# A change to a kernel

A Trainium2 kernel in raw Bass. Each change is traced through the code before it is run; then its result is given, and at the end why.

## The inputs

From the reference program:

~~~python
D_MODEL = 1024
BATCH = 1
SEQ = 256
DEPTH = 2
M_HEADS = 4
M_HEAD_DIM = 256
M_WIDTH = M_HEADS * M_HEAD_DIM
M_CHUNK = 128
CONV_WIDTH = 5
ATT_SLOTS = 8
ATT_HEAD_DIM = 64
ATT_PATTERNS = ((128, 1), (512, 4), (2048, 16))
N_PATTERNS = 3
ATT_HEADS = ATT_SLOTS * N_PATTERNS
ATT_WIDTH = ATT_HEADS * ATT_HEAD_DIM
ATT_OUT = ATT_SLOTS * ATT_HEAD_DIM
D_FF = -(-8 * D_MODEL // (3 * 256)) * 256
DN_ALPHA = (2 * DEPTH) ** 0.25
DN_BETA = (8 * DEPTH) ** -0.25
LN_EPS = 1e-5
NEG = -1e30
IN_SECTIONS = (2 * M_WIDTH, M_WIDTH, M_WIDTH, 4 * M_HEADS, 3 * ATT_WIDTH, 2 * D_MODEL)
N_IN = sum(IN_SECTIONS)
SSM_HEAD_DIM = 64
SSM_HEADS = D_MODEL // SSM_HEAD_DIM
SSM_WIDTH = SSM_HEADS * SSM_HEAD_DIM
SSM_GROUPS = 2
SSM_STATE = 128
SSM_CONV = 7
SSM_CHUNK = 128
ATTN_HEAD_DIM = 64
ATTN_HEADS = D_MODEL // ATTN_HEAD_DIM
ATTN_KV_HEADS = ATTN_HEADS // 4
ATTN_WIDTH = ATTN_HEADS * ATTN_HEAD_DIM
KV_WIDTH = ATTN_KV_HEADS * ATTN_HEAD_DIM
WINDOW = 128
ATTN_BLOCK = 128
def setup_inputs(seed=0):
    out = dict(first_inputs(seed))
    for name, value in second_inputs(seed + 1).items():
        if name != "x":
            out[name + "_2"] = value
    return out
def setup_inputs(seed=0):
    import zlib
    import numpy as np
    out = dict(_drawn_inputs(seed))
    spreads = {}
    factors = {'conv_w': 3.649,
     'conv_b': 64.0,
     'gn_w': 32.603,
     'b_ada': 3.549,
     'conv_b_2': 3.745,
     'attn_sink_2': 8.0,
     'ffn_conv_b_2': 8.0}
    for name, (base, spread) in spreads.items():
        noise = np.random.default_rng([zlib.crc32(name.encode()), seed]).standard_normal(out[name].shape)
        drawn = base * np.exp(spread * noise) if base else spread * noise
        out[name] = __import__('jax').numpy.asarray(drawn.astype(out[name].dtype))
    for name, factor in factors.items():
        out[name] = (out[name] * factor).astype(out[name].dtype)
    return out
~~~

## The kernel

This version passes the check below. Parts that the changes do not touch are left out, as marked.

~~~python
from contextlib import ExitStack
import math
import numpy as np
import concourse.bass as bass
from concourse import mybir
F32 = mybir.dt.float32
F32R = mybir.dt.float32r
ACT = mybir.ActivationFunctionType
ALU = mybir.AluOpType
AX = mybir.AxisListType.X
P = 128
T = 256
TT = T // P
D = 1024
KT = D // P
# ... lines 16 to 19 left out
FT = FF // P
FP = FT // 2
# ... lines 22 to 24 left out
SLOTS, AD = 8, 64
PATTERNS = ((128, 1), (512, 4), (2048, 16))
NPAT = len(PATTERNS)
ALPHA = (2 * DEPTH) ** 0.25
LN_EPS = 1e-5
RING = 3
SPLIT = 2
# ... lines 32 to 38 stand in the diff
V_CB = V_CW + TAPS1 * 2 * KT
V_GN = V_CB + 2 * KT
V_LN1G, V_LN1B, V_LN2G, V_LN2B = (V_GN + KT * n for n in range(1, 5))
V_END = V_LN2B + KT
def slope(pattern, slot):
    return float(np.exp2(-8.0 * (pattern * SLOTS + slot + 1) / (NPAT * SLOTS)))
# ... lines 45 to 49 left out
def interleave(cover, steps):
# ... lines 51 to 54 left out
        out += steps[done:want]
        done = want
# ... lines 57 to 68 stand in the diff
    plan += interleave(interleave(qkv, ml), ada[:KT])
    plan += interleave(interleave(late, att), ada[KT:3 * KT // 2])
    plan += [("wa", i) for i in range(4)] + [("wb", i) for i in range(2)]
    plan += [("wo", i) for i in range(4)] + [("ln", 0), ("u", 1)]
    for i in range(FP + 1):
        if i < FP:
            plan += [("w1", i), ("w3", i)]
        if i >= 1:
            plan += [("w2", i - 1)]
# ... lines 78 to 93 left out
def first_block(nc, ctx, A, hT, k):
    def sb(name, shape, dtype=F32):
        return ctx.enter_context(nc.sbuf_tensor(name, shape, dtype))
    def sem(name):
        return ctx.enter_context(nc.semaphore(name))
    ones_d, ones_m, ones1, ident, eps, one = k["ones_d"], k["ones_m"], k["ones1"], k["ident"], k["eps"], k["one"]
    PB, MB = k["PB"], k["MB"]
# ... lines 101 to 111 left out
    rstd = sb("rstd", [P, T])
    lnv = sb("lnv", [P, T])
# ... lines 114 to 121 left out
    den = sb("den", [P, ABUF])
    rden = sb("rden", [P, ABUF])
    area = -(-nc.sbuf_base // 64) * 64
    ctx.enter_context(nc.sbuf_tensor("area1", [P, (106 * KB + 64) // 4], F32))
    def place(name, shape, at, dtype=F32):
# ... lines 127 to 132 left out
    vA = place("vA", [P, TT, NPAT * SLOTS * AD], 40)
# ... lines 134 to 152 left out
    S = place("S", [P, ABUF, 2 * T], 76)
    PT = place("PT", [P, 2 * T], 90)
    o_hi = place("o_hi", [P, SLOTS // 2, T], 82, F32R)
    o_lo = place("o_lo", [P, SLOTS // 2, T], 86, F32R)
    hm = place("hm", [P, KT, T], 92)
    hf = place("hf", [P, 2, T], 92)
    sq = place("sq", [P, KT, T], 92)
# ... lines 160 to 165 stand in the diff
    s_used = sem("weights_used")
    s_hi = sem("weights_rounded")
# ... lines 168 to 176 left out
    s_oh = sem("attention_output_rounded")
# ... lines 178 to 223 left out
    s_hn = sem("branch_a_ready")
    s_qkv = sem("attention_qkv_ready")
# ... lines 226 to 232 stand in the diff
    s_o = sem("attention_output_ready")
    s_mix = sem("mixture_ready")
# ... lines 235 to 270 left out
    def subtract(eng, step, half):
        eng.wait_ge(s_hi, 2 * MAIN1.index(step) + half + 1)
        eng.tensor_tensor(part(w_lo, step, half), raw_half(step, half), part(w_hi, step, half).bitcast(F32),
                          ALU.subtract).then_inc(s_lo_pool if by_pool(step, half) else s_lo_dve, 1)
    def regrouped(ap):
        return ap.rearrange("p (a j b) -> p j a b", j=2, b=2)
    PIECES = [(0, 0, 0, T), (0, 1, P, T), (1, 0, 0, P), (1, 1, 0, T)]
    PLACE = [0, T, T + P, 2 * T]
    with nc.Block() as block:
        @block.sync
        def _(sp):
# ... lines 282 to 299 left out
        def _(pe):
# ... lines 301 to 317 left out
            def project(step, x):
                out = bank(step)
                for half in range(2):
                    hi, lo = (w.rearrange("p (k n) -> p k n", k=KT) for w in split(step, half))
# ... lines 322 to 325 left out
            def project_tokens(step, x):
# ... lines 327 to 329 left out
                hi, lo = (w[:, slot, :].rearrange("p (h k n) -> p k h n", h=2, k=KT) for w in (w_hi, w_lo))
# ... lines 331 to 336 left out
            def attention_scores(l, n):
                pair, j, odd = n // 4, n // 2 % 2, n % 2
                U = 2 * SLOTS * l + n
                if U >= 2:
                    pe.wait_ge(s_am, U - 1)
                lo = AD * odd
                qt = qkA[lo:lo + AD, :, j * P:(j + 1) * P]
                out = MB[n % 2]
                for g in range(NPAT):
                    f = g * SLOTS // 2 + pair
                    keys = qkA[lo:lo + AD, 12 + f, :] if g == 0 else qkA[lo:lo + AD, 12 + f, j * P:(j + 1) * P]
                    at, width = (0, T) if g == 0 else (T + (g - 1) * P, P)
                    m = pe.matmul(out[:, at:at + width], qt[:, f, :], keys, start=True, stop=True)
# ... lines 350 to 356 stand in the diff
                    m = pe.transpose(MB[2][:, b * P:(b + 1) * P], S[:, n % ABUF, b * P:(b + 1) * P], ident[:])
                m.then_inc(s_at, 1)
            def attention_values(l, n):
# ... lines 360 to 373 stand in the diff
                    pe.wait_ge(s_gw_lo, l + 1)
                    for tt in range(TT):
# ... lines 376 to 420 left out
                elif kind == "ml_norm":
                    pe.wait_ge(s_mp, N + 1)
                    for d, order in ((0, (0, 1)), (1, (3, 2))):
                        for n, piece in enumerate(order):
                            _, _, t0, t1 = PIECES[piece]
# ... lines 426 to 444 left out
                    m.then_inc(s_mmean if kind == "ml_mean" else s_mvar, 1)
                elif kind == "att":
# ... lines 447 to 455 stand in the diff
                elif kind == "wa":
                    pe.wait_ge(s_hn, l + 1)
                    project(step, (hm_hi, hm_lo))
                elif kind == "wb":
                    pe.wait_ge(s_o, SLOTS * l + SLOTS)
                    for half in range(2):
                        hi, lo = (w.rearrange("p (n k m) -> p n k m", n=2, k=4) for w in split(step, half))
                        for n in range(2):
                            for kt in range(4):
                                m = product(MB[2 * i + half][:, n * T:(n + 1) * T], (hi[:, n, kt, :], lo[:, n, kt, :]),
# ... lines 466 to 483 left out
                elif kind == "w2":
                    pe.wait_ge(s_hid, N + 1)
                    for kt in range(2):
                        hi, lo = split(step, kt)
# ... lines 488 to 495 left out
        def _(act):
            steps = [0]
            def link(ins):
                steps[0] += 1
                ins.then_inc(s_act, 1)
                act.wait_ge(s_act, steps[0])
# ... lines 502 to 504 left out
            def round_weights(n):
# ... lines 506 to 510 left out
                for half in range(2):
                    if n >= SPLIT:
                        act.wait_ge(s_used, 2 * (n - SPLIT) + half + 1)
                    act.activation(part(w_hi, step, half), raw_half(step, half), ACT.Copy).then_inc(s_hi, 1)
            for step in PLAN1:
# ... lines 516 to 519 left out
                if kind == "u":
# ... lines 521 to 528 left out
                    if i == 0:
                        act.activation(wgate_hi[:], wgate[:, l], ACT.Copy).then_inc(s_gw_hi, 1)
                        act.activation(one4, one[0:MH, 0:1].to_broadcast([MH, T]), ACT.Copy).then_inc(s_one, 1)
# ... lines 532 to 537 left out
                elif kind == "qk":
# ... lines 539 to 541 left out
                    act.activation(zc[:, i % 2, :, pad:pad + T], PB[b][:].rearrange("p (a t) -> p a t", a=2),
                                   ACT.Copy).then_inc(s_zc, 1)
                    act.wait_ge(s_cacc, N + 1)
                    act.activation(cth[:], cacc[:], ACT.Tanh, scale=0.5).then_inc(s_cth, 1)
                elif kind == "v":
                    b = result(step)
                    act.activation(vM[:, :, i * T:(i + 1) * T], PB[b][:].rearrange("p (a t) -> p a t", a=2),
                                   ACT.Copy).then_inc(s_v, 1)
                elif kind in ("aq", "ak", "av"):
                    b = result(step)
                    n = {"aq": 0, "ak": 6, "av": 12}[kind] + i
                    if kind == "av":
                        act.activation(vA[:, :, i * T:(i + 1) * T], PB[b][:].rearrange("p (a t) -> p a t", a=2),
                                       ACT.Copy).then_inc(s_qkv, 1)
                    else:
                        for half in range(2):
                            dst = qkA[:, 2 * n + half, :].rearrange("p (j a b) -> p j a b", j=2, b=2)
# ... lines 559 to 572 left out
                elif kind == "ml_values":
                    act.wait_ge(s_mv, N + 1)
                    act.activation(hm[:, 2 * i:2 * i + 2, :], MB[0][:].rearrange("p (a t) -> p a t", a=2),
                                   ACT.Copy).then_inc(s_hm, 1)
# ... lines 577 to 585 left out
                elif kind in ("o", "gbr"):
# ... lines 587 to 592 left out
                    if kind == "gbr" and i == 0:
                        act.wait_ge(s_hp, l + 1)
                        act.activation(hm_hi[:], hm[:], ACT.Copy).then_inc(s_hh, 1)
                elif kind == "att":
                    b = i % ABUF
                    if TURN <= i < 2 * SLOTS + TURN:
                        n = i - TURN
                        U = 2 * SLOTS * l + n
                        act.wait_ge(s_at, U + 1)
# ... lines 602 to 616 stand in the diff
                elif kind == "ln":
                    for n in range(2):
# ... lines 619 to 622 left out
                    link(act.activation(lnv[:], NB[i][1][:, 0:T], ACT.Ln, bias=eps[:, 0:1]))
                    act.activation(rstd[:], lnv[:], ACT.Exp, scale=-0.5).then_inc(s_rstd, 1)
                elif kind == "wb" and i == 1:
# ... lines 626 to 629 left out
                elif kind == "w3":
                    act.wait_ge(s_hf, N + 1)
                    act.activation(hid_hi[:, 2 * i:2 * i + 2, :], hf[:], ACT.Copy).then_inc(s_hidh, 1)
# ... lines 633 to 639 left out
        def _(dve):
            steps = [0]
            def link(ins):
                steps[0] += 1
                ins.then_inc(s_dve, 1)
                dve.wait_ge(s_dve, steps[0])
# ... lines 646 to 669 left out
            def halves(ap):
                return ap.rearrange("p (a t) -> p a t", a=2)
            link(dve.memset(zc[:], 0.0))
            for step in PLAN1:
# ... lines 674 to 791 left out
                elif kind in ("o", "gbr"):
# ... lines 793 to 805 left out
                        dve.tensor_tensor(hm[:], hm[:], og[:], ALU.mult).then_inc(s_hp, 1)
                    if kind == "gbr" and i == 0:
                        dve.wait_ge(s_hh, l + 1)
                        dve.tensor_tensor(hm_lo[:], hm[:], hm_hi[:].bitcast(F32), ALU.subtract).then_inc(s_hn, 1)
                elif kind == "att":
                    if i < 2 * SLOTS:
                        b = i % ABUF
                        pair, j, odd = i // 4, i // 2 % 2, i % 2
                        slot = 2 * pair + odd
                        dve.wait_ge(s_asc, 2 * SLOTS * l + i + 1)
                        if i >= ABUF:
                            dve.wait_ge(s_at, 2 * SLOTS * l + i - ABUF + 1)
                        for g in range(NPAT):
                            at, width = (0, T) if g == 0 else (T + (g - 1) * P, P)
                            table = j * T if g == 0 else 2 * T + (g - 1) * P
                            ins = dve.scalar_tensor_tensor(
                                out=S[:, b, at:at + width], in0=dist[:, table:table + width],
                                scalar=-slope(g, slot), in1=MB[i % 2][:, at:at + width], op0=ALU.mult, op1=ALU.add)
                        link(ins)
                        dve.tensor_reduce(mx[:, b:b + 1], S[:, b, :], AX, ALU.max).then_inc(s_am, 1)
# ... lines 826 to 840 stand in the diff
                    dve.tensor_tensor(mix[:, 2 * i:2 * i + 2, :], halves(PB[b][:]), gab[:, 2 * i:2 * i + 2, :],
                                      ALU.mult).then_inc(s_mix, 1)
                    dve.wait_ge(s_mix, 6 * l + i + 1)
                elif kind == "wb":
                    dve.wait_ge(s_used, done(step))
                    for n in range(2):
                        f = 4 * i + 2 * n
                        link(dve.tensor_tensor(sth[n][:], halves(MB[2 * i + n][:]), gab[:, KT + f:KT + f + 2, :], ALU.mult))
# ... lines 849 to 851 left out
                    if i == 1:
                        for n in range(2):
                            quad = slice(4 * n, 4 * n + 4)
                            dve.wait_ge(s_mh, 2 * l + n + 1)
                            dve.tensor_tensor(mix_lo[:, quad, :], mix[:, quad, :], mix_hi[:, quad, :].bitcast(F32),
                                              ALU.subtract).then_inc(s_ml, 1)
# ... lines 858 to 865 left out
                elif kind == "ln":
                    if i == 1:
                        dve.wait_ge(s_used, done(("w2", FP * l + FP - 1)))
# ... lines 869 to 874 left out
                    for n in range(2):
                        part = slice(4 * n, 4 * n + 4)
                        mean = NB[i][0][:, 0:T].rearrange("p (o t) -> p o t", o=1).to_broadcast([P, 4, T])
                        dve.tensor_tensor(cen[:, part, :], hT[:, part, :], mean, ALU.subtract).then_inc(s_cen, 1)
# ... lines 879 to 887 left out
                elif kind == "w3":
# ... lines 889 to 892 left out
                    dve.tensor_tensor(hf[:], sth[i % 2][:], halves(PB[b][:]), ALU.mult).then_inc(s_hf, 1)
                    dve.wait_ge(s_hf, N + 1)
                    dve.wait_ge(s_hidh, N + 1)
                    dve.tensor_tensor(hid_lo[:, 2 * i:2 * i + 2, :], hf[:], hid_hi[:, 2 * i:2 * i + 2, :].bitcast(F32),
                                      ALU.subtract).then_inc(s_hid, 1)
                    dve.wait_ge(s_hid, N + 1)
        @block.gpsimd
        def _(pool):
# ... lines 901 to 907 left out
    with nc.Block() as block:
        @block.gpsimd
        def _(pool):
            for s in own:
                pool.sem_clear(s)
SH, SP, SG, SN = 16, 64, 2, 128
TAPS2, TAPS_FF = 7, 3
XBC = 12
AH, KV = 16, 4
# ... lines 917 to 924 left out
V2_N2 = V2_SN + KT
V2_FW = V2_N2 + KT
# ... lines 927 to 935 stand in the diff
    plan += [("xbc", i) for i in range(1, 4)]
# ... lines 937 to 943 stand in the diff
    plan += [("rms", 1)]
    for i in range(FP + 1):
        if i < FP:
# ... lines 947 to 950 left out
WEIGHTED2 = ("xbc", "ak2", "av2", "aq2", "z", "wo2", "wg", "wu", "wd")
# ... lines 952 to 957 left out
def second_block(nc, ctx, A, hT, k):
    def sb(name, shape, dtype=F32):
        return ctx.enter_context(nc.sbuf_tensor(name, shape, dtype))
    def sem(name):
        return ctx.enter_context(nc.semaphore(name))
    ones_d, ones_g, ident, eps, one = k["ones_d"], k["ones_m"], k["ident"], k["eps"], k["one"]
    PB, MB = k["PB"], k["MB"]
# ... lines 965 to 974 left out
    rstd = sb("rstd2", [P, T])
    lnv = sb("lnv2", [P, T])
# ... lines 977 to 984 left out
    band = sb("band", [P, AH, 3 * P])
    mx = sb("mx2", [P, ABUF, 2])
# ... lines 987 to 992 stand in the diff
        return nc.alloc_sbuf_tensor_at(name, shape, dtype, offset=area + at * KB)
# ... lines 994 to 997 left out
    W = place("W2", [P, ABUF, 3 * T], 37)
# ... lines 999 to 1006 left out
    vA = place("vA2", [P, TT, KV * 64], 78)
# ... lines 1008 to 1011 left out
    o_hi = place("o2_hi", [P, KT, T], 26, F32R)
    o_lo = place("o2_lo", [P, KT, T], 34, F32R)
    S = place("S2", [P, ABUF, 2, T], 42)
    PT = place("PT2", [P, 4, P], 48)
# ... lines 1016 to 1021 left out
    with nc.Block() as block:
        @block.vector
        def _(dve):
# ... lines 1025 to 1037 left out
    s_oh = sem("att2_output_rounded")
# ... lines 1039 to 1083 left out
    s_v = sem("values_ready")
    s_q = sem("queries_ready")
# ... lines 1086 to 1092 stand in the diff
    s_o = sem("att2_output_ready")
    s_zf = sem("ff_conv_input_ready")
# ... lines 1095 to 1100 left out
    PIECES = [(0, 0, 0, T), (0, 1, P, T), (1, 0, 0, P), (1, 1, 0, T)]
# ... lines 1102 to 1122 left out
    def subtract(eng, step, half):
        eng.wait_ge(s_hi, 2 * CHUNKS2.index(step) + half + 1)
        eng.tensor_tensor(part(w_lo, step, half), raw_half(step, half), part(w_hi, step, half).bitcast(F32),
                          ALU.subtract).then_inc(s_lo_pool if by_pool(step, half) else s_lo_dve, 1)
# ... lines 1127 to 1134 left out
    def unit(n):
        return n // 4, n // 2 % 2, n % 2
    with nc.Block() as block:
        @block.sync
        def _(sp):
# ... lines 1140 to 1143 left out
            for c in range(len(CHUNKS2)):
# ... lines 1145 to 1150 left out
                if CHUNKS2[c][0] == "wg" and CHUNKS2[c][1] in [FP * l + 2 for l in range(DEPTH - 1)]:
                    sp.wait_ge(s_o, SH // 2 * (CHUNKS2[c][1] // FP + 1))
# ... lines 1153 to 1157 left out
        def _(pe):
# ... lines 1159 to 1175 left out
            def project(step, x):
                out = bank(step)
                for half in range(2):
                    hi, lo = (w.rearrange("p (k n) -> p k n", k=KT) for w in split(step, half))
# ... lines 1180 to 1183 left out
            def accumulate(step, banks, x, tile, first, last):
                for kt in range(2):
                    hi, lo = split(step, kt)
# ... lines 1187 to 1192 left out
            def attention_scores(l, n):
                kv, j, odd = unit(n)
                U = SH * l + n
# ... lines 1196 to 1199 left out
                if U >= 2:
                    pe.wait_ge(s_am, U - 1)
                lo = 64 * odd
                for a in range(2):
                    m = pe.matmul(MB[n % 2][:, a * T:(a + 1) * T], qT[lo:lo + 64, 2 * kv + a, j * P:(j + 1) * P],
                                  kT[lo:lo + 64, kv, :], start=True, stop=True)
# ... lines 1206 to 1212 stand in the diff
                    m = pe.transpose(MB[2][:, b * P:(b + 1) * P], S[:, n % ABUF, b // 2, b % 2 * P:(b % 2 + 1) * P], ident[:])
                m.then_inc(s_at, 1)
            def attention_values(l, n):
# ... lines 1216 to 1228 stand in the diff
                    for kt in range(KT):
                        if kt % 4 == 0:
# ... lines 1231 to 1258 left out
                elif kind == "av2":
# ... lines 1260 to 1262 left out
                    hi, lo = (w[:, slot, :].rearrange("p (h k n) -> p k h n", h=2, k=KT) for w in (w_hi, w_lo))
# ... lines 1264 to 1286 left out
                elif kind == "ssd":
# ... lines 1288 to 1295 left out
                    if i >= VALUES:
# ... lines 1297 to 1300 left out
                        for s, at in ((0, PLACE[0]), (1, PLACE[3])):
                            m = pe.matmul(MB[2 + h // 2 % 2][64 * (h % 2):64 * (h % 2) + 64, 0:T],
                                          xtok[:, s, h * SP:(h + 1) * SP], W[:, h % ABUF, at:at + T],
                                          start=s == 0, stop=s == 1)
                        m.then_inc(s_y, 1)
                elif kind == "ssd_norm":
# ... lines 1307 to 1310 left out
                                          start=n == 0, stop=n == 3)
                    m.then_inc(s_yvar, 1)
# ... lines 1313 to 1321 stand in the diff
                elif kind == "wo2":
                    if i in (0, 2):
                        pe.wait_ge(s_yn, 2 * l + i // 2 + 1)
                    if i >= 4:
                        pe.wait_ge(s_o, KT * l + 2 * (i - 4) + 2)
                    accumulate(step, PB, (y_hi, y_lo) if i < 4 else (o_hi, o_lo), 2 * (i % 4), i == 0, i == 7)
# ... lines 1328 to 1334 left out
        def _(act):
            steps = [0]
            def link(ins):
                steps[0] += 1
                ins.then_inc(s_act, 1)
                act.wait_ge(s_act, steps[0])
# ... lines 1341 to 1343 left out
            def round_weights(n):
# ... lines 1345 to 1347 left out
                for half in range(2):
                    if n >= SPLIT:
                        act.wait_ge(s_used, 2 * (n - SPLIT) + half + 1)
                    act.activation(part(w_hi, CHUNKS2[n], half), raw_half(CHUNKS2[n], half), ACT.Copy).then_inc(s_hi, 1)
            def halves(ap):
                return ap.rearrange("p (a t) -> p a t", a=2)
            for step in PLAN2:
# ... lines 1355 to 1358 left out
                if kind == "rms":
# ... lines 1360 to 1365 left out
                    act.activation(rstd[:], lnv[:], ACT.Exp, scale=-0.5).then_inc(s_rstd, 1)
# ... lines 1367 to 1374 left out
                    if i == 0:
                        act.activation(wdt_hi[:], wdt[:, l], ACT.Copy).then_inc(s_dw_hi, 1)
# ... lines 1377 to 1382 left out
                elif kind == "xbc":
# ... lines 1384 to 1386 left out
                    act.activation(zc[:, n % 2, :, pad:pad + T], halves(PB[b][:]), ACT.Copy).then_inc(s_zc, 1)
# ... lines 1388 to 1397 left out
                elif kind == "av2":
                    b = result(step)
                    act.activation(vA[:], halves(PB[b][:]), ACT.Copy).then_inc(s_v, 1)
                elif kind == "aq2":
                    b = result(step)
                    dst = qT[:, 2 * i:2 * i + 2, :].rearrange("p a (j t) -> p (a j) t", t=P)[:, :, ::-1]
                    act.activation(dst, PB[b][:].rearrange("p (a t) -> p a t", t=P), ACT.Copy, scale=0.125)\
                       .then_inc(s_q, 1)
                elif kind == "z":
# ... lines 1407 to 1409 left out
                    act.activation(sth[i % 2][:], halves(PB[b][:]), ACT.Tanh, scale=0.5).then_inc(s_zth, 1)
# ... lines 1411 to 1414 left out
                elif kind == "ssd":
                    if i < SH:
                        act.wait_ge(s_ex, SH * l + i + 1)
                        act.activation(W[:, i % ABUF, :], W[:, i % ABUF, :], ACT.Exp).then_inc(s_ee, 1)
# ... lines 1419 to 1421 left out
                elif kind == "ssd_norm":
                    act.wait_ge(s_yvar, l + 1)
                    link(act.activation(grs[:], halves(PB[0][:]), ACT.Ln, bias=eps[:, 0:1]))
                    act.activation(grs[:], grs[:], ACT.Exp, scale=-0.5).then_inc(s_yrs, 1)
                    for n in range(2):
                        act.wait_ge(s_yf, 2 * l + n + 1)
                        act.activation(y_hi[:, 4 * n:4 * n + 4, :], yT[:, 4 * n:4 * n + 4, :], ACT.Copy)\
                           .then_inc(s_yh, 1)
                elif kind == "att2":
                    b = i % ABUF
                    if TURN <= i < SH + TURN:
                        n = i - TURN
                        act.wait_ge(s_at, SH * l + n + 1)
# ... lines 1435 to 1448 stand in the diff
                                                 bias=nmx[:, b, odd:odd + 1], accum_out=den[:, b, odd:odd + 1])
                        ins.then_inc(s_ae, 1)
                elif kind == "wg":
# ... lines 1452 to 1454 left out
                    act.activation(zf[:, i % 2, :, padf:padf + T], halves(PB[b][:]), ACT.Copy).then_inc(s_zf, 1)
                elif kind == "wu":
# ... lines 1457 to 1459 left out
                    act.activation(hid_hi[:, 2 * i:2 * i + 2, :], hf[:], ACT.Copy).then_inc(s_hidh, 1)
        @block.vector
        def _(dve):
            steps = [0]
            def link(ins):
                steps[0] += 1
                ins.then_inc(s_dve, 1)
                dve.wait_ge(s_dve, steps[0])
            def halves(ap):
                return ap.rearrange("p (a t) -> p a t", a=2)
# ... lines 1470 to 1492 left out
            for step in PLAN2:
# ... lines 1494 to 1497 left out
                if kind == "rms":
# ... lines 1499 to 1505 left out
                    for n in range(2):
                        quad = slice(4 * n, 4 * n + 4)
                        dve.wait_ge(s_uh, 2 * N + n + 1)
                        dve.tensor_tensor(u_lo[:, quad, :], uf[:, quad, :], u_hi[:, quad, :].bitcast(F32),
                                          ALU.subtract).then_inc(s_u, 1)
# ... lines 1511 to 1557 left out
                elif kind == "z":
                    dve.wait_ge(s_zth, N + 1)
                    b = turn(step)
                    dve.scalar_tensor_tensor(out=zs[:, 2 * i:2 * i + 2, :], in0=sth[i % 2][:], scalar=1.0,
                                             in1=halves(PB[b][:]), op0=ALU.add, op1=ALU.mult).then_inc(s_zs, 1)
                elif kind == "ssd":
                    if i < SH:
                        dve.wait_ge(s_bc, SH * l + i + 1)
                        if i >= ABUF:
                            dve.wait_ge(s_y, SH * l + i - ABUF + 1)
# ... lines 1568 to 1584 left out
                    if i > VALUES and i % 2 == 0:
                        pair = (i - 4) // 2
                        dve.wait_ge(s_y, SH * l + 2 * pair + 2)
                        dve.scalar_tensor_tensor(out=yT[:, pair, :], in0=xbc[:, pair, :], scalar=column(l, V2_D + pair),
                                                 in1=MB[2 + pair % 2][:, 0:T], op0=ALU.mult, op1=ALU.add).then_inc(s_yT, 1)
# ... lines 1590 to 1595 left out
                elif kind == "ssd_norm":
# ... lines 1597 to 1603 left out
                    for n in range(2):
                        quad = slice(4 * n, 4 * n + 4)
                        dve.wait_ge(s_yh, 2 * l + n + 1)
                        dve.tensor_tensor(y_lo[:, quad, :], yT[:, quad, :], y_hi[:, quad, :].bitcast(F32),
                                          ALU.subtract).then_inc(s_yn, 1)
                elif kind == "att2":
                    if i < SH:
                        (kv, j, odd), b = unit(i), i % ABUF
                        h = 4 * kv + odd
                        dve.wait_ge(s_asc, SH * l + i + 1)
                        if i == 0:
                            dve.wait_ge(s_bandd, 16)
                        if i >= ABUF:
                            dve.wait_ge(s_at, SH * l + i - ABUF + 1)
                        at = P * (1 - j)
                        link(dve.tensor_tensor(S[:, b], halves(MB[i % 2][:]), band[:, h:h + 3:2, at:at + T], ALU.add))
                        link(dve.tensor_reduce(mx[:, b, :], S[:, b], AX, ALU.max))
# ... lines 1621 to 1623 left out
                        dve.tensor_tensor(es[:, b, :], sink, mx[:, b, :], ALU.subtract).then_inc(s_am, 1)
                    if 1 <= i <= SH:
# ... lines 1626 to 1641 stand in the diff
                        dve.tensor_tensor(hT[:, 2 * n:2 * n + 2, :], hT[:, 2 * n:2 * n + 2, :], halves(PB[n][:]), ALU.add)\
                           .then_inc(s_x, 1)
# ... lines 1644 to 1647 left out
                elif kind == "wu":
# ... lines 1649 to 1653 left out
                    dve.tensor_tensor(hf[:], sth[i % 2][:], halves(PB[b][:]), ALU.mult).then_inc(s_hf, 1)
                    dve.wait_ge(s_hf, N + 1)
                    dve.wait_ge(s_hidh, N + 1)
                    dve.tensor_tensor(hid_lo[:, 2 * i:2 * i + 2, :], hf[:], hid_hi[:, 2 * i:2 * i + 2, :].bitcast(F32),
                                      ALU.subtract).then_inc(s_hid, 1)
                elif kind == "add":
                    dve.wait_ge(s_used, done(("wd", FP * l + FP - 1)))
# ... lines 1661 to 1665 left out
        def _(pool):
# ... lines 1667 to 1669 left out
    with nc.Block() as block:
        @block.gpsimd
        def _(pool):
            for s in own:
                pool.sem_clear(s)
def epilogue(nc, A, hT, k):
    with ExitStack() as own:
        def sb(name, shape):
            return own.enter_context(nc.sbuf_tensor(name, shape, F32))
        def sem(name):
            return own.enter_context(nc.semaphore(name))
        sq, lnv, rstd, w = sb("f_sq", [P, KT, T]), sb("f_lnv", [P, T]), sb("f_rstd", [P, T]), sb("f_w", [P, KT])
# ... lines 1682 to 1684 left out
        with nc.Block() as block:
            @block.sync
            def _(sp):
# ... lines 1688 to 1693 left out
            def _(pe):
# ... lines 1695 to 1700 left out
            def _(act):
# ... lines 1702 to 1704 left out
                act.activation(lnv[:], k["PB"][0][:, 0:T], ACT.Ln, bias=k["eps"][:, 0:1]).then_inc(s_ln, 1)
# ... lines 1706 to 1708 left out
            def _(dve):
# ... lines 1710 to 1714 left out
def prologue(nc, ctx, A, hT, k):
    with ExitStack() as own:
        def sb(name, shape):
            return own.enter_context(nc.sbuf_tensor(name, shape, F32))
        sems = []
        def sem(name):
            sems.append(own.enter_context(nc.semaphore(name)))
            return sems[-1]
        x, cen, sq = sb("x", [P, KT, T]), sb("x_cen", [P, KT, T]), sb("x_sq", [P, KT, T])
        c, lnv, rstd = sb("c", [P, D]), sb("x_lnv", [P, T]), sb("x_rstd", [P, T])
# ... lines 1725 to 1735 left out
        with nc.Block() as block:
            @block.sync
            def _(sp):
# ... lines 1739 to 1750 left out
            def _(pe):
# ... lines 1752 to 1762 left out
            def _(act):
# ... lines 1764 to 1773 left out
            def _(dve):
# ... lines 1775 to 1800 left out
        with nc.Block() as block:
            @block.gpsimd
            def _(pool):
                for s in sems:
                    pool.sem_clear(s)
def build(nc, A, parts=2):
    with ExitStack() as ctx:
        def sb(name, shape):
            return ctx.enter_context(nc.sbuf_tensor(name, shape, F32))
        k = {"ones_d": sb("ones_d", [P, P]), "ones_m": sb("ones_m", [P, P]),
             "ident": sb("ident", [P, P]), "eps": sb("eps", [P, 1]), "one": sb("one", [P, 1])}
        hT = sb("hT", [P, KT, T])
        k["PB"] = [ctx.enter_context(nc.psum_tensor(f"projected{i}", [P, 2 * T], F32)) for i in range(BANKS)]
        k["MB"] = [ctx.enter_context(nc.psum_tensor(f"mixed{i}", [P, 2 * T], F32)) for i in range(4)]
# ... lines 1815 to 1826 left out
        with nc.Block() as block:
            @block.sync
            def _(sp):
# ... lines 1830 to 1869 left out
def layout(inputs):
# ... lines 1871 to 1882 left out
    w2, up = a["w_in_2"], a["w_up_2"]
# ... lines 1884 to 1921 left out
~~~

## The check

Each version is built for the chip and then run in the instruction-level simulator with its race detector on. The run must end, and the outputs must be finite and agree with the reference within bounds. A version can fail by a data race, a semaphore race, a deadlock, NaN or inf, wrong values, a read of memory that it has not written, or a refusal by the build. The simulator fills memory that was never written with NaN and refuses most reads of bytes that still belong to an earlier tile.

## Change 1, to the kernel above

~~~diff
--- before.py
+++ after.py
@@ -32,7 +32,7 @@
 HALF = CHUNK // 2
 AHEAD = SPLIT
 KB = 1024
-TURN, VALUES = 2, 3
+TURN, VALUES, OUTPUT = 2, 3, 4
 ABUF = 3
 BANKS = 4
 V_ADA, V_NEXT, V_CW = 0, 6 * KT, 8 * KT
@@ -57,12 +57,12 @@
     return out
 COUNT1 = {"u": 2, "qk": 8, "gate": 1, "v": 4, "aq": 6, "ak": 6, "av": 6, "ada": 3 * KT, "ada_next": KT,
           "ml_scores": MH, "ml_norm": MH, "ml_values": MH, "ml_mean": 1, "ml_var": 1, "o": 4, "gbr": 8,
-          "att": 2 * SLOTS + VALUES, "wa": 4, "wb": 2, "wo": 4, "ln": 2, "w1": FP, "w3": FP, "w2": FP}
+          "att": 2 * SLOTS + OUTPUT, "wa": 4, "wb": 2, "wo": 4, "ln": 2, "w1": FP, "w3": FP, "w2": FP}
 def plan_first():
     ada = [("ada", i) for i in range(KT, 3 * KT)]
     ml = [(s, h) for h in range(MH) for s in ("ml_scores", "ml_norm", "ml_values")]
     ml += [("ml_mean", 0), ("ml_var", 0)]
-    att = [("att", i) for i in range(2 * SLOTS + VALUES)]
+    att = [("att", i) for i in range(2 * SLOTS + OUTPUT)]
     late = [("o", i) for i in range(4)] + [("gbr", i) for i in range(8)]
     qkv = [(k, i) for k in ("aq", "ak", "av") for i in range(6)]
     plan = [("u", 0), ("qk", 0), ("gate", 0)] + [("qk", i) for i in range(1, 8)] + [("v", i) for i in range(4)]
@@ -160,6 +160,7 @@
     mask = place("mask", [P, 3 * T], 100)
     dist = place("dist", [P, 3 * T], 103)
     one4 = lnv[0:MH, :]
+    O = [rstd, lnv]
     gtok = sb("gtok", [P, TT, 16])
     sth = [cth, cacc]
     s_landed = [sem(f"weights_landed{i}") for i in range(RING)]
@@ -226,7 +227,9 @@
     s_asc = sem("attention_scores_done")
     s_am = sem("attention_max_ready")
     s_ae = sem("attention_exps_ready")
-    s_an = sem("attention_probs_ready")
+    s_rd = sem("attention_inverse_ready")
+    s_oe = sem("attention_values_scaled")
+    s_ot = sem("attention_output_turned")
     s_at = sem("attention_probs_turned")
     s_pt = sem("attention_turned_copied")
     s_av = sem("attention_values_done")
@@ -350,7 +353,7 @@
                 m.then_inc(s_asc, 1)
             def attention_turn(l, n):
                 U = 2 * SLOTS * l + n
-                pe.wait_ge(s_an, U + 1)
+                pe.wait_ge(s_ae, U + 1)
                 if U:
                     pe.wait_ge(s_pt, U)
                 for b in range(4):
@@ -360,14 +363,20 @@
                 pair, j, odd = n // 4, n // 2 % 2, n % 2
                 U = 2 * SLOTS * l + n
                 pe.wait_ge(s_pt, U + 1)
-                if odd == 0 and U:
-                    pe.wait_ge(s_o, U // 2)
-                out = MB[3][AD * odd:AD * odd + AD, j * P:(j + 1) * P]
+                if U >= 4:
+                    pe.wait_ge(s_oe, U - 3)
+                out = MB[3][:, n % 4 * AD:(n % 4 + 1) * AD]
                 for b in range(4):
                     g, s = ((0, b) if b < 2 else (b - 1, j))
                     f = (g * SLOTS + 2 * pair + odd) * AD
-                    m = pe.matmul(out, vA[:, s, f:f + AD], PT[:, b * P:(b + 1) * P], start=b == 0, stop=b == 3)
+                    m = pe.matmul(out, PT[:, b * P:(b + 1) * P], vA[:, s, f:f + AD], start=b == 0, stop=b == 3)
                 m.then_inc(s_av, 1)
+            def attention_output(l, n):
+                M = SLOTS * l + n // 2
+                pe.wait_ge(s_oe, 2 * M + 2)
+                if M:
+                    pe.wait_ge(s_o, M)
+                pe.transpose(MB[3][:, T:T + P], O[n // 2 % 2][:, 0:P], ident[:]).then_inc(s_ot, 1)
             for step in PLAN1:
                 kind, N, l, i = local(step)
                 if kind == "gate":
@@ -447,9 +456,11 @@
                     if i == 0:
                         pe.wait_ge(s_qkv, 18 * l + 18)
                         pe.wait_ge(s_mrs, l + 1)
+                    if i >= OUTPUT and i % 2:
+                        attention_output(l, i - OUTPUT)
                     if i < 2 * SLOTS:
                         attention_scores(l, i)
-                    if i >= VALUES:
+                    if VALUES <= i < 2 * SLOTS + VALUES:
                         attention_values(l, i - VALUES)
                     if TURN <= i < 2 * SLOTS + TURN:
                         attention_turn(l, i - TURN)
@@ -602,15 +613,17 @@
                         if U:
                             act.wait_ge(s_av, U)
                         act.activation(PT[:], MB[2][:], ACT.Copy).then_inc(s_pt, 1)
-                    n = i - VALUES
+                    n = i - OUTPUT
                     if n > 0 and n % 2:
                         pair, j = n // 4, n // 2 % 2
-                        act.wait_ge(s_av, 2 * SLOTS * l + n + 1)
+                        act.wait_ge(s_ot, SLOTS * l + n // 2 + 1)
                         dst = o_hi[:, pair, :].rearrange("p (a j b) -> p j a b", j=2, b=2)[:, j]
-                        act.activation(dst, MB[3][:, j * P:(j + 1) * P].rearrange("p (a b) -> p a b", b=2),
+                        act.activation(dst, MB[3][:, T:T + P].rearrange("p (a b) -> p a b", b=2),
                                        ACT.Copy).then_inc(s_oh, 1)
                     if i < 2 * SLOTS:
                         act.wait_ge(s_am, 2 * SLOTS * l + i + 1)
+                        if 2 * SLOTS * l + i >= ABUF:
+                            act.wait_ge(s_rd, 2 * SLOTS * l + i - ABUF + 1)
                         link(act.activation(nmx[:, b:b + 1], mx[:, b:b + 1], ACT.Copy, scale=-1.0))
                         act.activation(S[:, b, :], S[:, b, :], ACT.Exp, bias=nmx[:, b:b + 1],
                                        accum_out=den[:, b:b + 1]).then_inc(s_ae, 1)
@@ -826,15 +839,22 @@
                     if 1 <= i <= 2 * SLOTS:
                         b = (i - 1) % ABUF
                         dve.wait_ge(s_ae, 2 * SLOTS * l + i)
-                        link(dve.reciprocal(rden[:, b:b + 1], den[:, b:b + 1]))
-                        dve.tensor_scalar(S[:, b, :], S[:, b, :], rden[:, b:b + 1], None, ALU.mult)\
-                           .then_inc(s_an, 1)
+                        dve.reciprocal(rden[:, b:b + 1], den[:, b:b + 1]).then_inc(s_rd, 1)
                     n = i - VALUES
+                    if 0 <= n < 2 * SLOTS:
+                        U, M = 2 * SLOTS * l + n, SLOTS * l + n // 2
+                        dve.wait_ge(s_av, U + 1)
+                        dve.wait_ge(s_rd, U + 1)
+                        if M >= 2:
+                            dve.wait_ge(s_ot, M - 1)
+                        dve.tensor_scalar(O[n // 2 % 2][:, n % 2 * AD:(n % 2 + 1) * AD], MB[3][:, n % 4 * AD:(n % 4 + 1) * AD],
+                                          rden[:, n % ABUF:n % ABUF + 1], None, ALU.mult).then_inc(s_oe, 1)
+                    n = i - OUTPUT
                     if n > 0 and n % 2:
                         pair, j = n // 4, n // 2 % 2
                         dve.wait_ge(s_oh, SLOTS * l + n // 2 + 1)
                         hi, lo = (o[:, pair, :].rearrange("p (a j b) -> p j a b", j=2, b=2)[:, j] for o in (o_hi, o_lo))
-                        dve.tensor_tensor(lo, MB[3][:, j * P:(j + 1) * P].rearrange("p (a b) -> p a b", b=2),
+                        dve.tensor_tensor(lo, MB[3][:, T:T + P].rearrange("p (a b) -> p a b", b=2),
                                           hi.bitcast(F32), ALU.subtract).then_inc(s_o, 1)
                 elif kind == "wa":
                     b = result(step)
@@ -927,9 +947,9 @@
 V2_FB = V2_FW + TAPS_FF * FT
 V2_SINK = V2_FB + FT
 V2_END = V2_SINK + AH
-WO_AFTER = (3, 5, 7, 9, 11, 13, 16, SH + VALUES - 1)
+WO_AFTER = (3, 5, 7, 9, 11, 13, 16, SH + OUTPUT - 1)
 COUNT2 = {"rms": 2, "dt": 1, "xbc": XBC // 2, "dt_columns": 1, "cb": 1, "ak2": 1, "av2": 1, "aq2": 4, "z": 4,
-          "x_turn": 4, "ssd": SH + VALUES, "ssd_gate": 1, "att2": SH + VALUES, "ssd_norm": 1, "wo2": 8,
+          "x_turn": 4, "ssd": SH + VALUES, "ssd_gate": 1, "att2": SH + OUTPUT, "ssd_norm": 1, "wo2": 8,
           "wg": FP, "wu": FP, "wd": FP, "add": 1}
 def plan_second():
     plan = [("rms", 0), ("dt", 0), ("xbc", 4), ("xbc", 5), ("dt_columns", 0), ("xbc", 0), ("cb", 0)]
@@ -937,7 +957,7 @@
     ssd = [("x_turn", i) for i in range(4)] + [("ssd", i) for i in range(SH + VALUES)]
     plan += interleave([("ak2", 0), ("av2", 0)] + [("aq2", i) for i in range(4)] + [("z", i) for i in range(4)], ssd)
     plan += [("ssd_gate", 0), ("att2", 0), ("att2", 1), ("ssd_norm", 0)]
-    for i in range(2, SH + VALUES):
+    for i in range(2, SH + OUTPUT):
         plan += [("att2", i)]
         if i in WO_AFTER:
             plan += [("wo2", WO_AFTER.index(i))]
@@ -987,6 +1007,8 @@
     nmx = sb("nmx2", [P, ABUF, 2])
     es = sb("es", [P, ABUF, 2])
     den = sb("den2", [P, ABUF, 2])
+    rden = sb("rden2", [P, ABUF, 2])
+    O = [x[:].rearrange("p (a o d) -> p a o d", a=2, o=2) for x in (rstd, lnv)]
     area = -(-nc.sbuf_base // 64) * 64
     ctx.enter_context(nc.sbuf_tensor("area2", [P, (80 * KB + 64) // 4], F32))
     def place(name, shape, at, dtype=F32):
@@ -1086,7 +1108,9 @@
     s_asc = sem("att2_scores_done")
     s_am = sem("att2_max_ready")
     s_ae = sem("att2_exps_ready")
-    s_an = sem("att2_probs_ready")
+    s_rd = sem("att2_inverse_ready")
+    s_oe = sem("att2_values_scaled")
+    s_ot = sem("att2_output_turned")
     s_at = sem("att2_probs_turned")
     s_pt = sem("att2_turned_copied")
     s_av = sem("att2_values_done")
@@ -1206,7 +1230,7 @@
                 m.then_inc(s_asc, 1)
             def attention_turn(l, n):
                 U = SH * l + n
-                pe.wait_ge(s_an, U + 1)
+                pe.wait_ge(s_ae, U + 1)
                 if U:
                     pe.wait_ge(s_pt, U)
                 for b in range(4):
@@ -1216,13 +1240,23 @@
                 kv, j, odd = unit(n)
                 U = SH * l + n
                 pe.wait_ge(s_pt, U + 1)
-                if odd == 0 and U:
-                    pe.wait_ge(s_o, U // 2)
+                if U >= 2:
+                    pe.wait_ge(s_oe, U - 1)
                 for a in range(2):
+                    at = odd * P + a * 64
                     for s in range(TT):
-                        m = pe.matmul(MB[3][64 * odd:64 * odd + 64, a * P:(a + 1) * P], vA[:, s, kv * 64:(kv + 1) * 64],
-                                      PT[:, 2 * a + s, :], start=s == 0, stop=s == 1)
+                        m = pe.matmul(MB[3][:, at:at + 64], PT[:, 2 * a + s, :], vA[:, s, kv * 64:(kv + 1) * 64],
+                                      start=s == 0, stop=s == 1)
                 m.then_inc(s_av, 1)
+            def attention_output(l, n):
+                M = SH // 2 * l + n // 2
+                pe.wait_ge(s_oe, 2 * M + 2)
+                if M:
+                    pe.wait_ge(s_o, M)
+                for a in range(2):
+                    m = pe.transpose(MB[3][:, T + a * P:T + (a + 1) * P], O[n // 2 % 2][:, a].rearrange("p o d -> p (o d)"),
+                                     ident[:])
+                m.then_inc(s_ot, 1)
             for step in PLAN2:
                 kind, N, l, i = local(step)
                 if kind == "rms":
@@ -1313,9 +1347,11 @@
                 elif kind == "att2":
                     if i == 0:
                         pe.wait_ge(s_yT, KT * l + KT)
+                    if i >= OUTPUT and i % 2:
+                        attention_output(l, i - OUTPUT)
                     if i < SH:
                         attention_scores(l, i)
-                    if i >= VALUES:
+                    if VALUES <= i < SH + VALUES:
                         attention_values(l, i - VALUES)
                     if TURN <= i < SH + TURN:
                         attention_turn(l, i - TURN)
@@ -1435,14 +1471,16 @@
                         if SH * l + n:
                             act.wait_ge(s_av, SH * l + n)
                         act.activation(PT[:].rearrange("p a b -> p (a b)"), MB[2][:], ACT.Copy).then_inc(s_pt, 1)
-                    n = i - VALUES
+                    n = i - OUTPUT
                     if n > 0 and n % 2:
                         kv, j, _ = unit(n)
-                        act.wait_ge(s_av, SH * l + n + 1)
+                        act.wait_ge(s_ot, SH // 2 * l + n // 2 + 1)
                         act.activation(o_hi[:, 2 * kv:2 * kv + 2, j * P:(j + 1) * P][:, :, ::-1],
-                                       halves(MB[3][:, 0:2 * P]), ACT.Copy).then_inc(s_oh, 1)
+                                       halves(MB[3][:, T:2 * T]), ACT.Copy).then_inc(s_oh, 1)
                     if i < SH:
                         act.wait_ge(s_am, SH * l + i + 1)
+                        if SH * l + i >= ABUF:
+                            act.wait_ge(s_rd, SH * l + i - ABUF + 1)
                         act.activation(es[:, b, :], es[:, b, :], ACT.Exp)
                         for odd in range(2):
                             ins = act.activation(S[:, b, odd, :], S[:, b, odd, :], ACT.Exp,
@@ -1626,16 +1664,23 @@
                         b = (i - 1) % ABUF
                         dve.wait_ge(s_ae, SH * l + i)
                         link(dve.tensor_tensor(den[:, b, :], den[:, b, :], es[:, b, :], ALU.add))
-                        link(dve.reciprocal(den[:, b, :], den[:, b, :]))
-                        for odd in range(2):
-                            ins = dve.tensor_scalar(S[:, b, odd, :], S[:, b, odd, :], den[:, b, odd:odd + 1], None, ALU.mult)
-                        ins.then_inc(s_an, 1)
+                        dve.reciprocal(rden[:, b, :], den[:, b, :]).then_inc(s_rd, 1)
                     n = i - VALUES
+                    if 0 <= n < SH:
+                        U, M = SH * l + n, SH // 2 * l + n // 2
+                        dve.wait_ge(s_av, U + 1)
+                        dve.wait_ge(s_rd, U + 1)
+                        if M >= 2:
+                            dve.wait_ge(s_ot, M - 1)
+                        dve.tensor_tensor(O[n // 2 % 2][:, :, n % 2, :], MB[3][:, n % 2 * P:(n % 2 + 1) * P].rearrange("p (a d) -> p a d", a=2),
+                                          rden[:, n % ABUF, :].rearrange("p (a o) -> p a o", o=1).to_broadcast([P, 2, 64]),
+                                          ALU.mult).then_inc(s_oe, 1)
+                    n = i - OUTPUT
                     if n > 0 and n % 2:
                         kv, j, _ = unit(n)
                         dve.wait_ge(s_oh, KT * l + n // 2 + 1)
                         hi, lo = (o[:, 2 * kv:2 * kv + 2, j * P:(j + 1) * P][:, :, ::-1] for o in (o_hi, o_lo))
-                        dve.tensor_tensor(lo, halves(MB[3][:, 0:2 * P]), hi.bitcast(F32), ALU.subtract).then_inc(s_o, 1)
+                        dve.tensor_tensor(lo, halves(MB[3][:, T:2 * T]), hi.bitcast(F32), ALU.subtract).then_inc(s_o, 1)
                 elif kind == "wo2" and i == 7:
                     dve.wait_ge(s_used, done(step))
                     for n in range(4):
~~~

### Trace

1. Hunks in order.
- Constants: `OUTPUT = 4`. `COUNT1["att"]` and the `att` plan grow from 19 to 20 steps.
- `O = [rstd, lnv]` becomes SBUF staging.
- `s_an` is replaced by `s_rd`, `s_oe`, `s_ot`.
- PE `attention_turn` waits on `s_ae`, so `S` is transposed unnormalised.
- PE `attention_values` swaps operands and writes `MB[3][:, n % 4 * AD:...]`, gated by `s_oe >= U - 3`. The `s_o` wait is removed.
- New PE `attention_output` transposes `O` into `MB[3][:, T:T + P]`. It is called at odd `i >= 4`.
- ACT copies `o_hi` from `MB[3][:, T:T + P]` after `s_ot`, and waits on `s_rd` before `Exp`.
- DVE writes `rden` (`s_rd`), scales `MB[3]` into `O` (`s_oe`), and takes `lo` from `MB[3][:, T:T + P]`.
- Second block: `WO_AFTER`, `COUNT2` and the plan grow by one step; new `rden2`; `O` is a view of `rstd2`, `lnv2`; the same three semaphores and the same PE, ACT and DVE changes, with values at `at = odd * P + a * 64` and output at `MB[3][:, T:2 * T]`.

2. Build legality. The values matmul takes `PT[:, b*P:(b+1)*P]` as stationary [128,128] and `vA[:, s, f:f + AD]` as moving [128,64], giving [128,64] fp32. The transpose reads `O[..][:, 0:P]` [128,128] from SBUF. The new DVE ops have one PSUM tensor input each; `rden` lies in SBUF. `rden2` adds 3 × 2 × 4 = 24 bytes per partition and each block gains two semaphores net; the totals are left out. `MB[3]` is `[P, 2 * T]` fp32, 512 × 4 = 2048 bytes. The Trainium skill, "PSUM — Partial Sum Buffer", gives a bank as 2 KiB per partition, so `MB[3]` is the size of one bank. No operand breaks an engine rule.

3. Schedule of block 1, `l = 0`, per step `i`.
- PE: `attention_output(i-4)` at odd i ≥ 5, scores(i), values(i-3), turn(i-2).
- ACT: `PT` copy(i-2), `o_hi` copy(i-4) for odd n, `Exp`(i).
- DVE: bias and max(i), reciprocal(i-1), scale(i-3), `lo`(i-4) for odd n.

Counts per layer: 16 each on `s_av`, `s_rd`, `s_oe`; 8 each on `s_ot`, `s_oh`, `s_o` (n = 1, 3, …, 15, the last at i = 19). These match `pe.wait_ge(s_o, SLOTS * l + SLOTS)` in `wb`.

4. Can the waits form a cycle? At i = 5 PE needs `s_oe >= 2`, DVE scale(1) of step 4, which needs `s_av >= 2` (PE step 4) and `s_rd >= 2` (DVE step 2). At i = 7 PE needs `s_oe >= 4` and `s_o >= 1`; the latter is DVE `lo` of step 5, after `s_oh >= 1` and `s_ot >= 1`. ACT at i = 3 needs `s_rd >= 1`, DVE step 1. DVE scale with M = 2 (n = 4, step 7) needs `s_ot >= 1`, PE step 5. At i = 19 PE needs `s_oe >= 16` (DVE step 18) and `s_o >= 7` (step 17). Every wait points backwards in the step order, so no deadlock appears.

5. Is `S` or `den` overwritten early? DVE rewrites `S[:, b]` after `dve.wait_ge(s_at, ... i - ABUF + 1)`, which follows turn and so `Exp`. `den[:, b]` is rewritten by `Exp`(i) only after `act.wait_ge(s_rd, ... i - ABUF + 1)`. Both close on those lines.

6. Who touches `MB[3]` around steps 3 and 4? Values(0) writes columns 0:64 on all 128 partitions and raises `s_av` to 1. DVE step 3 runs `dve.wait_ge(s_av, U + 1)` and `dve.wait_ge(s_rd, U + 1)` with U = 0, then reads `MB[3][:, 0:64]` and raises `s_oe` to 1. PE step 4 runs values(1) into columns 64:128. Its waits are `pe.wait_ge(s_pt, U + 1)` = 2, and `if U >= 4` is false, so `s_oe` is not consulted.

7. Does an earlier PE wait cover scale(0)? Before values(1) PE has passed: scores(4) with `s_am >= 3` (DVE step 2); turn(1) with `s_ae >= 2` and `s_pt >= 1`; `s_pt >= 2`. ACT's `PT` copy(1) opens step 3 and waits `s_at >= 2` and `s_av >= 1`; before it ACT had waited `s_am >= 3` for `Exp`(2). The latest DVE event known to PE is therefore the reduce of step 2. Scale(0) sits at the end of DVE step 3. The printed PE `att` branch holds no other wait. The PE write of values(1) and the DVE read of scale(0) are unordered.

8. Does the difference in columns help? The same PSUM page states that two engines on one bank × quadrant collide even at disjoint columns, and that PSUM must be guarded by bank × quadrant and not by address. Both accesses cover all four quadrants of `MB[3]`. In the kernel before the change, `if odd == 0 and U: pe.wait_ge(s_o, U // 2)` kept PE out until ACT and DVE had read, and the readers waited for the odd half through `s_av`. That wait is removed. Its replacement `s_oe >= U - 3` guards only the same columns four trips back: values(8) waits for scale(4). This is a bank conflict with no ordering on any schedule.

9. Further pairs in that bank. At i = 5, `attention_output(1)` waits `s_oe >= 2`, then values(2) follows with only `s_pt >= 3` and `s_am >= 4`. ACT's `o_hi` copy reads columns 256:384 after `s_ot >= 1`, later in ACT step 5 than the `PT` copy, so it is unordered with values(2). DVE scale(2) reads columns 128:192 with no wait on `s_oh`, so ACT and DVE reads are unordered as well. A middle trip such as values(9) against scale(8) repeats step 7.

10. `rden` reuse. Reciprocal(3) at DVE step 4 rewrites `rden[:, 0]`, which scale(0) read at step 3. Between them lies `link(ins)` on the step 4 `scalar_tensor_tensor`, a completion wait on a later instruction of the DVE queue, which the PSUM page calls strict FIFO. At step 16 no `link` runs: in the `att` branch reciprocal(15) rewrites slot 0 after scale(12), behind `s_ae >= 16`, and `s_am >= 16` was raised before scale(12). That same-engine write-after-read is a possible second, later race.

11. `O` aliasing. `rstd` columns 0:128 are written by scale(0) and scale(1) before `s_oe >= 2` releases the transpose. `lnv` also holds `one4`; PE's `s_mrs` wait at i = 0 precedes `s_av`, but the readers of `one4` are left out. Rewrites of `O` wait `s_ot >= M - 1`.

12. Values, if ordered. `start=b == 0` clears the bank's bits but not data, and each group finishes before the next opens. The transposed `O` gives partitions `odd * 64 + d`, the old layout, so the numbers should agree.

13. Block 2. Values(1) has `if U >= 2` false and later trips wait `s_oe >= U - 1`, scale(U-2), while scale(U-1) reads the same bank. The fault of step 8 recurs, later in the run.

14. Weighing. No build refusal, deadlock or unwritten read shows in the printed lines. First met, and certain on every schedule, is the unordered PE write and DVE read of bank `MB[3]` at values(1) and scale(0) in layer 0. The ACT pairs of step 9, the `rden` reuse and block 2 come after. The forecast is a data race reported as a PSUM bank conflict.

Verdict before the run: it fails with a data race (chance of passing: 6 in 100).

### Result

The version failed with a data race.

~~~text
PsumBankConflict: PSUM bank conflict (core 0): DVE READ(mixed3) and the earlier PE WRITE(mixed3) both use PSUM bank 7, partitions 0-31, and nothing orders them: the earlier instruction is PE instruction #1764 and engine DVE is only synchronized with PE instructions through #1753.
Prior Instruction I-2535 :  PE Matmult out=[dt.float32@mixed3_set+64:[[512, 128], [1, 64]]] in=[dt.float32@vA_202_set+1088:[[3072, 128], [1, 64]], dt.float32@PT_223_set+384:[[512, 128], [1, 128]]] start_tensor_calc=False stop_tensor_calc=True tile_size=(128, 128) tile_position=(0, 0)  update:S[attention_values_done]++1
Current Instruction I-12618 : DVE TensorScalarPtr wait:S[attention_inverse_ready]>=1 out=[dt.float32@rstd_set:[[256, 128], [1, 64]]] in=[dt.float32@mixed3_set:[[512, 128], [1, 64]], dt.float32@rden_set:[[3, 128], [1, 1]]] op0=AluOpType.mult reverse0=False op1=AluOpType.bypass reverse1=False apply_transpose=False is_tensor_scalar_addr=False is_scalar_tensor_tensor=False is_tensor_tensor_scan=False negate_second_output=False  update:S[attention_values_scaled]++1
~~~

## Trying a fix

Steps 6 to 8 found this: DVE scale(0), waiting `attention_inverse_ready`>=1, reads `mixed3` unordered with PE #1764, values(1) at +64; DVE knows PE only through #1753. Steps 9, 10 and 13 name the siblings. The cure needs bank-wide waits, with each output pair read before the next values.

~~~diff
--- before.py
+++ after.py
@@ -364,6 +364,8 @@
                 U = 2 * SLOTS * l + n
                 pe.wait_ge(s_pt, U + 1)
-                if U >= 4:
-                    pe.wait_ge(s_oe, U - 3)
+                if U:
+                    pe.wait_ge(s_oe, U)
+                if odd == 0 and U:
+                    pe.wait_ge(s_o, U // 2)
                 out = MB[3][:, n % 4 * AD:(n % 4 + 1) * AD]
                 for b in range(4):
@@ -607,4 +609,11 @@
                 elif kind == "att":
                     b = i % ABUF
+                    n = i - OUTPUT
+                    if n > 0 and n % 2:
+                        pair, j = n // 4, n // 2 % 2
+                        act.wait_ge(s_ot, SLOTS * l + n // 2 + 1)
+                        dst = o_hi[:, pair, :].rearrange("p (a j b) -> p j a b", j=2, b=2)[:, j]
+                        act.activation(dst, MB[3][:, T:T + P].rearrange("p (a b) -> p a b", b=2),
+                                       ACT.Copy).then_inc(s_oh, 1)
                     if TURN <= i < 2 * SLOTS + TURN:
                         n = i - TURN
@@ -614,11 +623,4 @@
                             act.wait_ge(s_av, U)
                         act.activation(PT[:], MB[2][:], ACT.Copy).then_inc(s_pt, 1)
-                    n = i - OUTPUT
-                    if n > 0 and n % 2:
-                        pair, j = n // 4, n // 2 % 2
-                        act.wait_ge(s_ot, SLOTS * l + n // 2 + 1)
-                        dst = o_hi[:, pair, :].rearrange("p (a j b) -> p j a b", j=2, b=2)[:, j]
-                        act.activation(dst, MB[3][:, T:T + P].rearrange("p (a b) -> p a b", b=2),
-                                       ACT.Copy).then_inc(s_oh, 1)
                     if i < 2 * SLOTS:
                         act.wait_ge(s_am, 2 * SLOTS * l + i + 1)
@@ -841,4 +843,11 @@
                         dve.wait_ge(s_ae, 2 * SLOTS * l + i)
                         dve.reciprocal(rden[:, b:b + 1], den[:, b:b + 1]).then_inc(s_rd, 1)
+                    n = i - OUTPUT
+                    if n > 0 and n % 2:
+                        pair, j = n // 4, n // 2 % 2
+                        dve.wait_ge(s_oh, SLOTS * l + n // 2 + 1)
+                        hi, lo = (o[:, pair, :].rearrange("p (a j b) -> p j a b", j=2, b=2)[:, j] for o in (o_hi, o_lo))
+                        dve.tensor_tensor(lo, MB[3][:, T:T + P].rearrange("p (a b) -> p a b", b=2),
+                                          hi.bitcast(F32), ALU.subtract).then_inc(s_o, 1)
                     n = i - VALUES
                     if 0 <= n < 2 * SLOTS:
@@ -850,11 +859,5 @@
                         dve.tensor_scalar(O[n // 2 % 2][:, n % 2 * AD:(n % 2 + 1) * AD], MB[3][:, n % 4 * AD:(n % 4 + 1) * AD],
                                           rden[:, n % ABUF:n % ABUF + 1], None, ALU.mult).then_inc(s_oe, 1)
-                    n = i - OUTPUT
-                    if n > 0 and n % 2:
-                        pair, j = n // 4, n // 2 % 2
-                        dve.wait_ge(s_oh, SLOTS * l + n // 2 + 1)
-                        hi, lo = (o[:, pair, :].rearrange("p (a j b) -> p j a b", j=2, b=2)[:, j] for o in (o_hi, o_lo))
-                        dve.tensor_tensor(lo, MB[3][:, T:T + P].rearrange("p (a b) -> p a b", b=2),
-                                          hi.bitcast(F32), ALU.subtract).then_inc(s_o, 1)
+                        dve.wait_ge(s_oe, U + 1)
                 elif kind == "wa":
                     b = result(step)
@@ -1241,6 +1244,8 @@
                 U = SH * l + n
                 pe.wait_ge(s_pt, U + 1)
-                if U >= 2:
-                    pe.wait_ge(s_oe, U - 1)
+                if U:
+                    pe.wait_ge(s_oe, U)
+                if odd == 0 and U:
+                    pe.wait_ge(s_o, U // 2)
                 for a in range(2):
                     at = odd * P + a * 64
@@ -1466,4 +1471,10 @@
                 elif kind == "att2":
                     b = i % ABUF
+                    n = i - OUTPUT
+                    if n > 0 and n % 2:
+                        kv, j, _ = unit(n)
+                        act.wait_ge(s_ot, SH // 2 * l + n // 2 + 1)
+                        act.activation(o_hi[:, 2 * kv:2 * kv + 2, j * P:(j + 1) * P][:, :, ::-1],
+                                       halves(MB[3][:, T:2 * T]), ACT.Copy).then_inc(s_oh, 1)
                     if TURN <= i < SH + TURN:
                         n = i - TURN
@@ -1472,10 +1483,4 @@
                             act.wait_ge(s_av, SH * l + n)
                         act.activation(PT[:].rearrange("p a b -> p (a b)"), MB[2][:], ACT.Copy).then_inc(s_pt, 1)
-                    n = i - OUTPUT
-                    if n > 0 and n % 2:
-                        kv, j, _ = unit(n)
-                        act.wait_ge(s_ot, SH // 2 * l + n // 2 + 1)
-                        act.activation(o_hi[:, 2 * kv:2 * kv + 2, j * P:(j + 1) * P][:, :, ::-1],
-                                       halves(MB[3][:, T:2 * T]), ACT.Copy).then_inc(s_oh, 1)
                     if i < SH:
                         act.wait_ge(s_am, SH * l + i + 1)
@@ -1666,4 +1671,10 @@
                         link(dve.tensor_tensor(den[:, b, :], den[:, b, :], es[:, b, :], ALU.add))
                         dve.reciprocal(rden[:, b, :], den[:, b, :]).then_inc(s_rd, 1)
+                    n = i - OUTPUT
+                    if n > 0 and n % 2:
+                        kv, j, _ = unit(n)
+                        dve.wait_ge(s_oh, KT * l + n // 2 + 1)
+                        hi, lo = (o[:, 2 * kv:2 * kv + 2, j * P:(j + 1) * P][:, :, ::-1] for o in (o_hi, o_lo))
+                        dve.tensor_tensor(lo, halves(MB[3][:, T:2 * T]), hi.bitcast(F32), ALU.subtract).then_inc(s_o, 1)
                     n = i - VALUES
                     if 0 <= n < SH:
@@ -1676,10 +1687,5 @@
                                           rden[:, n % ABUF, :].rearrange("p (a o) -> p a o", o=1).to_broadcast([P, 2, 64]),
                                           ALU.mult).then_inc(s_oe, 1)
-                    n = i - OUTPUT
-                    if n > 0 and n % 2:
-                        kv, j, _ = unit(n)
-                        dve.wait_ge(s_oh, KT * l + n // 2 + 1)
-                        hi, lo = (o[:, 2 * kv:2 * kv + 2, j * P:(j + 1) * P][:, :, ::-1] for o in (o_hi, o_lo))
-                        dve.tensor_tensor(lo, halves(MB[3][:, T:2 * T]), hi.bitcast(F32), ALU.subtract).then_inc(s_o, 1)
+                        dve.wait_ge(s_oe, U + 1)
                 elif kind == "wo2" and i == 7:
                     dve.wait_ge(s_used, done(step))
~~~

Values(n) now waits for every earlier scale and, at even n, for the last output pair. `o_hi` moves before the `PT` copy and `lo` before the scale: left in place, either would close a wait cycle. The DVE wait on `s_oe` orders `rden` reuse. Counts and space stay unchanged. The main risks are a missed cycle and left-out readers of `rstd`, `lnv` or `one4`; passing is likely. Chance of passing: 80 in 100.

The patched version passed the check.

The run confirms that the waits and the reordered reads satisfy the check in both blocks; it was not made on a chip. The patch cures the fault. It gives up the overlap of one trip's values matmuls with the previous trip's scale and output reads. The risk named for `rstd`, `lnv` and `one4` rested on left-out readers.

## Why change 1 failed

The deciding rule comes from the Trainium skill, "PSUM — Partial Sum Buffer": two engines on one bank × quadrant collide even at disjoint columns. Before the change, `pe.wait_ge(s_o, U // 2)` and ACT's `s_av` wait, with DVE's `s_oh` wait behind it, kept the engines apart.

A chip would be harmed whenever the accesses overlap: status 1004 and wrong reads (not run).

The trace in hindsight. Steps 6 to 8 decided it and named the reported pair.

Step 9 is false in "so it is unordered with values(2)": the `PT` copy of ACT step 5 has U = 3 and waits `s_av >= 3`, so the `o_hi` copy follows values(2). The unordered write is values(3). Step 7's "holds no other wait" omits `s_qkv` and `s_mrs` at i = 0, which order nothing here. Step 13 is too wide in "later trips": for even U ≥ 2 an earlier `attention_output` has already waited `s_oe >= 2 * M + 2` = U, so values(U) follows scale(U-1) and only odd trips are open against the scale. The same wait puts step 8's values(8) after scale(7).

Step 4 is too wide in "Every wait points backwards in the step order": DVE scale(i-3) waits for PE values(i-3) of the same step, and ACT's `PT` copy(i-2) for turn(i-2) of the same step. These waits close no cycle, and its conclusion of no deadlock stands.

Step 7 rested on the left-out waits of interleaved `o`, `gbr` and `ada` steps; the message shows that none orders the pair. Step 11 rested on left-out readers of `one4`.

Step 10's `rden` reuse is ordered in the patched version by `dve.wait_ge(s_oe, U + 1)`. The patched version also closes the open pairs of steps 9 and 13.

To carry over. When a change rotates results through column slices of one PSUM tensor and loosens a wait to "same columns, some trips back", work out which 2 KiB banks the slices lie in. For each bank, check that any two accesses by different engines in the same quadrants are ordered, whichever columns they touch, two reads included. Start with the trips where the wait is skipped.
